# A change to a kernel

A Trainium2 kernel in raw Bass. Each change is traced through the code before it is run; then its result is given, and at the end why.

## The inputs

From the reference program:

~~~python
D_MODEL = 1024
BATCH = 1
SEQ = 256
DEPTH = 2
DA_HEADS = 4
DA_HEAD_DIM = 64
DA_V_DIM = 2 * DA_HEAD_DIM
ROPE_THETA = 500000.0
ROPE_ROT_DIM = DA_HEAD_DIM // 4
Q_BLOCK = 128
RET_HEADS = 4
RET_QK_DIM = 64
RET_V_DIM = 2 * RET_QK_DIM
RET_CHUNK = 128
RET_ROPE_THETA = 10000.0
DA_Q_W = DA_HEADS * 2 * DA_HEAD_DIM
DA_K_W = DA_HEADS * 2 * DA_HEAD_DIM
DA_V_W = DA_HEADS * DA_V_DIM
RET_Q_W = RET_HEADS * RET_QK_DIM
RET_K_W = RET_HEADS * RET_QK_DIM
RET_V_W = RET_HEADS * RET_V_DIM
RET_G_W = RET_V_W
GATE_W = 2 * D_MODEL
IN_W = DA_Q_W + DA_K_W + DA_V_W + RET_Q_W + RET_K_W + RET_V_W + RET_G_W + GATE_W
D_FF = 2816
N_EXPERTS = 8
TOP_K = 2
N_DENSE = (DEPTH + 1) // 2
N_MOE = DEPTH // 2
EPS = 1e-6
kernel_name = "hybrid_diffattn_retention_gated_moe"
_drawn_inputs = setup_inputs
def setup_inputs(seed: int = 0) -> dict:
    key = jax.random.key(seed)
    ks = jax.random.split(key, 24)
    f32 = jnp.float32
    def nrm(k, shape, fan_in):
        return jax.random.normal(k, shape, f32) * (fan_in ** -0.5)
    def gain(k, shape):
        return 1.0 + 0.05 * jax.random.normal(k, shape, f32)
    x = jax.random.normal(ks[0], (BATCH, SEQ, D_MODEL), f32)
    positions = jnp.broadcast_to(jnp.arange(SEQ, dtype=jnp.int32)[None, :], (BATCH, SEQ))
    return {
        "x": x,
        "positions": positions,
        "attn_norm": gain(ks[1], (DEPTH, D_MODEL)),
        "w_in": nrm(ks[2], (DEPTH, D_MODEL, IN_W), D_MODEL),
        "da_q_norm": gain(ks[3], (DEPTH, DA_HEAD_DIM)),
        "da_k_norm": gain(ks[4], (DEPTH, DA_HEAD_DIM)),
        "lam_q1": 0.1 * jax.random.normal(ks[5], (DEPTH, DA_HEAD_DIM), f32),
        "lam_k1": 0.1 * jax.random.normal(ks[6], (DEPTH, DA_HEAD_DIM), f32),
        "lam_q2": 0.1 * jax.random.normal(ks[7], (DEPTH, DA_HEAD_DIM), f32),
        "lam_k2": 0.1 * jax.random.normal(ks[8], (DEPTH, DA_HEAD_DIM), f32),
        "da_subln": gain(ks[9], (DEPTH, DA_V_DIM)),
        "w_proj_da": nrm(ks[10], (DEPTH, DA_V_W, D_MODEL), DA_V_W),
        "w_proj_ret": nrm(ks[11], (DEPTH, RET_V_W, D_MODEL), RET_V_W),
        "w_out": nrm(ks[12], (DEPTH, D_MODEL, D_MODEL), D_MODEL),
        "ffn_norm": gain(ks[13], (DEPTH, D_MODEL)),
        "dense_w1": nrm(ks[14], (N_DENSE, D_MODEL, D_FF), D_MODEL),
        "dense_w3": nrm(ks[15], (N_DENSE, D_MODEL, D_FF), D_MODEL),
        "dense_w2": nrm(ks[16], (N_DENSE, D_FF, D_MODEL), D_FF),
        "w_router": nrm(ks[17], (N_MOE, D_MODEL, N_EXPERTS), D_MODEL),
        "moe_w1": nrm(ks[18], (N_MOE, N_EXPERTS, D_MODEL, D_FF), D_MODEL),
        "moe_w3": nrm(ks[19], (N_MOE, N_EXPERTS, D_MODEL, D_FF), D_MODEL),
        "moe_w2": nrm(ks[20], (N_MOE, N_EXPERTS, D_FF, D_MODEL), D_FF),
    }
def setup_inputs(seed=0):
    import zlib
    import numpy as np
    out = dict(_drawn_inputs(seed))
    spreads = {}
    factors = {}
    for name, (base, spread) in spreads.items():
        noise = np.random.default_rng([zlib.crc32(name.encode()), seed]).standard_normal(out[name].shape)
        drawn = base * np.exp(spread * noise) if base else spread * noise
        out[name] = __import__('jax').numpy.asarray(drawn.astype(out[name].dtype))
    for name, factor in factors.items():
        out[name] = (out[name] * factor).astype(out[name].dtype)
    return out
~~~

## The kernel

This version passes the check below. Parts that the changes do not touch are left out, as marked.

~~~python
import math
from contextlib import ExitStack
import numpy as np
import concourse.bass as bass
from concourse import mybir
F32 = mybir.dt.float32
F32R = mybir.dt.float32r
I32 = mybir.dt.int32
U32 = mybir.dt.uint32
ALU = mybir.AluOpType
ACT = mybir.ActivationFunctionType
AX = mybir.AxisListType
P = 128
SEQ = 256
TT = SEQ // P
D = 1024
KC = D // P
DEPTH = 2
HEADS = 4
HD = 64
# ... lines 21 to 32 left out
UNIT = 2048
RAW, SPLIT = 6, 3
# ... lines 35 to 42 left out
MOE_BASE = MIX_BASE[1] + MIX_UNITS
OVER_BASE = MOE_BASE + E * FFN_UNITS
IN_ORDER = [0, 1, 3, 4, 5, 2, 6, 7, 8, 9]
ROOTS = 6
Y_ZERO = (E - 1) * P
# ... lines 48 to 53 stand in the diff
RIN = 13312
MIX_WORDS = RIN + HEADS * 384
def _columns(widths):
    at, out = 0, {}
    for name, w in widths:
        out[name] = (at, w)
        at += w
    return out, at
COLS, COLS_W = _columns([("g_attn", DEPTH * KC), ("ident", P), ("g_ffn", DEPTH * KC), ("g_sub", DEPTH),
# ... lines 63 to 69 stand in the diff
    i = np.arange(P)
    c = {}
    c["ident"] = np.eye(P)
    c["mask"] = np.where(i[None, :] <= i[:, None], 0.0, MASKED)
    lg = np.log1p(-np.exp2(-5.0 - np.arange(HEADS)))
    rel = np.arange(SEQ)[None, :] - i[:, None]
    dec = np.where(rel[:, None] >= 0, np.exp(lg[None, :, None] * np.maximum(rel, 0)[:, None]), 0.0)
    c["decay"] = (dec * HD ** -0.5).reshape(P, HEADS * SEQ)
    f = np.concatenate([1.0 / np.power(np.float32(th), np.arange(n, dtype=np.float32) / np.float32(n))
                        for th, n in ((DA_THETA, DA_HALF), (RET_THETA, RET_HALF))])
    c["freq"] = np.broadcast_to(f, (P, NF))
    c["iota"] = np.broadcast_to(i, (P, P))
    c["stack"] = (i[:, None] < 2 * E) & (i[:, None] % E == np.arange(E)[None, :])
    c["spare"] = X_SPARE + P * np.arange(2 * TT)[None, :] + i[:, None]
    c["before"] = i[:, None] < i[None, :]
    return {k: v.astype(np.float32) for k, v in c.items()}
def build(nc, x, xT, positions, units_d, zeros_d, cols_d, rows_d, out):
    ctx = ExitStack()
    with ctx:
        def sb(name, shape, dt=F32):
            return ctx.enter_context(nc.sbuf_tensor(name, shape, dt))
        def sem(name):
            return ctx.enter_context(nc.semaphore(name))
# ... lines 93 to 99 left out
        gT_h = over("gT_h", FC * SEQ, F32R)
        gT_l = over("gT_l", FC * SEQ, F32R)
# ... lines 102 to 105 left out
        hn_h = over("hn_h", TT * D, F32R)
        hn_l = over("hn_l", TT * D, F32R)
# ... lines 108 to 121 left out
        raw = sb("raw", [P, RAW, UNIT])
        wh = sb("wh", [P, SPLIT, UNIT], F32R)
        wl = sb("wl", [P, SPLIT, UNIT], F32R)
# ... lines 125 to 128 left out
        cols = sb("cols", [P, COLS_W])
        rows = sb("rows", [P, ROWS_W])
        ones = sb("ones", [P, P])
# ... lines 132 to 138 left out
        ident, mask, iota, before, freq, g_sub, stack, g_qk_t, spare = (
            col(n) for n in ("ident", "mask", "iota", "before", "freq", "g_sub", "stack", "g_qk_t", "spare"))
# ... lines 141 to 153 left out
        g_subs = sb("g_subs", [P, DEPTH])
        lamp = sb("lamp", [P, 2, DEPTH, HD])
        lams = sb("lams", [P, 2, DEPTH])
        lame = sb("lame", [P, 2, DEPTH])
        lamn = sb("lamn", [P, DEPTH])
        wr_hl = sb("wr_hl", [P, KC, 2 * E], F32R)
        lgT = sb("lgT", [2 * E, SEQ])
# ... lines 161 to 187 left out
        yrow = sb("yrow", [P, 2, TT])
        yidx = sb("yidx", [P, 2, TT], I32)
        xrow = sb("xrow", [P, 2, TT])
        xidx = sb("xidx", [P, 2, TT], I32)
# ... lines 192 to 203 stand in the diff
        hi_ready = sem("hi_ready")
        lo_ready = sem("lo_ready")
        unit_used = sem("unit_used")
        dchain = sem("dchain")
# ... lines 208 to 211 left out
        pool_const = sem("pool_const")
# ... lines 213 to 216 left out
        xt_hi = sem("xt_hi")
        xt_lo = sem("xt_lo")
# ... lines 219 to 300 left out
        class Units:
# ... lines 302 to 304 left out
            def at(self, const, per):
                return const if self.i is None else const + self.i * per
            def count(self, j):
                return self.at(self.base + j + 1, self.per)
            def before(self, j, n):
                c = self.base + j + 1 - n
                return None if self.i is None and c < 1 else self.at(c, self.per)
# ... lines 312 to 315 left out
            def landed(self, j):
# ... lines 317 to 322 left out
                return self.at(32 * c, 32 * (self.per // self.raw_slots))
        def load_unit(eng, U, j, n):
            v = U.before(j, U.raw_slots)
            if v is not None:
                eng.wait_ge(lo_ready, v)
            to = raw[:, U.raw_slot(j), :].rearrange("p (a n) -> p a n", a=2)
            for a, of in enumerate(unit_halves(n)):
                eng.dma_start(to[:, a, :], of).then_inc(landed[U.raw_slot(j)], 16)
        def split_hi(act, U, j):
            act.wait_ge(landed[U.raw_slot(j)], U.landed(j))
            v = U.before(j, SPLIT)
            if v is not None:
                act.wait_ge(unit_used, v)
            nc.scalar.activation(wh[:, U.split_slot(j), :], raw[:, U.raw_slot(j), :], ACT.Copy).then_inc(hi_ready, 1)
        def split_lo(dve, U, j):
            dve.wait_ge(hi_ready, U.count(j))
            v = U.before(j, SPLIT)
            if v is not None:
                dve.wait_ge(unit_used, v)
            s = U.split_slot(j)
            nc.vector.tensor_tensor(wl[:, s, :], raw[:, U.raw_slot(j), :], wh[:, s, :].bitcast(F32),
                                    ALU.subtract).then_inc(lo_ready, 1)
        def product(o, xh, xl, bh, bl, start, stop):
# ... lines 346 to 377 stand in the diff
                    between()
                for o, cols in outs:
                    last = product(o, xT[0][:, c, cols], xT[1][:, c, cols],
                                   wh[:, s, a * 512:(a + 1) * 512], wl[:, s, a * 512:(a + 1) * 512],
                                   start and a == 0, stop and a == len(chunks) - 1)
            last.then_inc(unit_used, 1)
        tok = [slice(t * P, (t + 1) * P) for t in range(TT)]
        gT3 = [g[:, :].rearrange("p (c n) -> p c n", c=FC) for g in (gT_h, gT_l)]
        moe_gT3 = [g[:, :].rearrange("p (c n) -> p c n", c=FC) for g in (moe_gT_h, moe_gT_l)]
        xs3 = xs[:, :].rearrange("p (t n) -> p t n", t=TT)
# ... lines 388 to 419 stand in the diff
                        sp.dma_start(cols[:, COLS_LAST:], cols_d[:, COLS_LAST:]).then_inc(decay_in, 16)
                if l == 0:
                    U = Units(DENSE_BASE)
                    for u in range(FFN_UNITS):
                        load_unit(sp, U, u, DENSE_BASE + u)
            U = Units(MOE_BASE)
            for j in range(E * FFN_UNITS):
                load_unit(sp, U, j, MOE_BASE + j)
            sp.wait_ge(table_ready, 1)
            n_over = sp.value_load(otab[0:1, 0:1], min_val=0, max_val=3)
            with sp.If(n_over > 0):
                with sp.Fori(0, n_over) as k:
                    e = sp.value_load(otab[0:1, bass.ds(k + 8, 1)], min_val=0, max_val=E - 1)
                    U = Units(OVER_BASE, k, FFN_UNITS, SPLIT)
                    for u in range(FFN_UNITS):
                        load_unit(sp, U, u, FFN_UNITS * e + (MOE_BASE + u))
            out_v = out[0].rearrange("(t p) d -> p t d", p=P)
            for n in range(2):
                sp.wait_ge(h_add, n_over * 4 + 6 + 2 * n)
                sp.dma_start(out_v[:, :, n * 512:(n + 1) * 512], h[:, :, n * 512:(n + 1) * 512]).then_inc(stored, 16)
            sp.wait_ge(stored, 32)
        @block.gpsimd
        def _(pool):
            nc.gpsimd.memset(nhalf[:, :], -0.5).then_inc(pool_const, 1)
            nc.gpsimd.memset(ones[:, :], 1.0).then_inc(pool_const, 1)
            pool.wait_ge(pool_const, 2)
# ... lines 446 to 450 left out
            for l in range(DEPTH):
# ... lines 452 to 455 left out
                zr4 = mx(ZR, 1024).rearrange("p (t g d) -> p t g d", t=TT, d=HD)
# ... lines 457 to 468 left out
                tt(mx(ZG, 1024), mx(ZG, 1024), mx(SGA, 1024), ALU.mult).then_inc(silu_ready, 1)
# ... lines 470 to 476 left out
            pool.wait_ge(unit_used, MIX_BASE[1] + MIX_UNITS)
# ... lines 478 to 485 left out
            def send_rows():
# ... lines 487 to 489 left out
                for t in range(TT):
                    for a in range(2):
                        pool.indirect_dma_start(x_d[:, :], bass.IndirectOffsetOnAxis(ap=xidx[:, a, t:t + 1], axis=0),
                                                back[t][:, 0:D], None).then_inc(x_sent, 16)
            def load_rows(k):
# ... lines 495 to 498 left out
                for b in range(2):
                    pool.dma_start(back[2 + b][:, 0:D], x_d[(2 * k + b) * P:(2 * k + b + 1) * P, :]).then_inc(x_back, 16)
# ... lines 501 to 507 left out
            pool.wait_ge(y_sent, 16 * E)
            for t in range(TT):
                for a in range(2):
                    pool.indirect_dma_start(back[2 * t + a][:, 0:D], None, y_d[:, :],
                                            bass.IndirectOffsetOnAxis(ap=yidx[:, a, t:t + 1], axis=0))\
# ... lines 513 to 531 stand in the diff
                        c = 2 * r + a
                        ins = nc.scalar.activation(XT_h[:, c, :], hT(n, c), ACT.Copy, scale=gain[:, c:c + 1])
                    ins.then_inc(xt_hi, 1)
            def squares(n, to=xs3):
                if n == 0:
# ... lines 537 to 546 left out
            def lambda_exps():
                act.wait_ge(lam_sum, 1)
                nc.scalar.activation(lame[:, :, :], lams[:, :, :], ACT.Exp).then_inc(lam_exp, 1)
                nc.scalar.activation(wr_hl[:, :, 0:E], wr, ACT.Copy).then_inc(wr_hi, 1)
            def mixers(l):
# ... lines 552 to 567 stand in the diff
                e0 = mx(ZR, 1024).rearrange("p (c h n) -> p c h n", c=2, h=HEADS)
                e1 = mx(ZQK, 2048).rearrange("p (c h n) -> p c h n", c=2, h=HEADS)
                def evac(g):
                    act.wait_ge(unit_used, U.count(2 * g + 1))
                    if g == 0:
                        act.wait_ge(rs_ready, ROOTS * l + 1)
                    for t in range(TT):
                        acc = ps[:, 2 * (g % 2) + t, :]
                        if g < 2:
                            to = mx(ZQK + t * 1024 + g * 512, 512)
                        elif g < 6:
                            to = mx((ZR, ZRV, ZG, ZV)[g - 2] + t * 512, 512)
                        else:
                            to = mx((SGA, SGB)[(g - 6) // 2] + t * 1024 + (g % 2) * 512, 512)
                        if g < 2:
                            at = t * 1024 + g * 512
                            nc.scalar.activation(xs[:, at:at + 512], acc, ACT.Square, scale=rn[:, t:t + 1])
                        if g == 4:
                            nc.scalar.activation(mx(SGA + t * 512, 512), acc, ACT.Sigmoid, scale=rn[:, t:t + 1])
                        ins = nc.scalar.activation(to, acc, ACT.Copy if g < 6 else ACT.Sigmoid, scale=rn[:, t:t + 1])
                    ins.then_inc(in_evac, 1)
                def zt_copy(r):
                    act.wait_ge(zt_tr, 6 * l + r + 1)
                    nc.scalar.activation(qkT[:, r] if r < 4 else retT[:, r - 4], ps[:, 4 + r % 4, :], ACT.Copy,
                                         scale=g_qk_t[:, 2 * l + r // 2:2 * l + r // 2 + 1] if r < 4 else 1.0)\
                        .then_inc(zt_cp, 1)
                def exps(k):
                    act.wait_ge(nb_ready, 3 * l + k + 1)
                    for c in range(2):
                        for hd in ((0, 1), (2, 3), (0, 1, 2, 3))[k]:
                            t, n = (1, SEQ) if k < 2 else (0, P)
# ... lines 599 to 606 left out
                def pd_copy(r):
                    act.wait_ge(pd_tr, 3 * l + r + 1)
                    nc.scalar.activation(pdT[:, r], ps[:, (4, 5, 5)[r], :], ACT.Copy).then_inc(pd_cp, 1)
# ... lines 610 to 615 left out
                def out_squares(t):
                    act.wait_ge(da_o, 2 * l + 2 - t)
                    nc.scalar.activation(mx(RETT + t * 512, 512), ps[:, 5 - t, :], ACT.Square).then_inc(osq, 1)
                def yt(r):
                    act.wait_ge(yt_tr, 4 * l + r + 1)
                    c = 2 * (r % 2)
                    nc.scalar.activation((YR_h if r < 2 else XT_h)[:, c:c + 2, :],
                                         ps[:, (6, 7, 4, 5)[r], :].rearrange("p (a n) -> p a n", a=2),
                                         ACT.Copy, scale=1.0 if r < 2 else g_subs[:, l:l + 1]).then_inc(yt_hi, 1)
# ... lines 625 to 674 left out
            def dense():
                def sigm(j):
                    act.wait_ge(unit_used, Units(DENSE_BASE).count(2 * j + 1))
# ... lines 678 to 712 left out
            nc.scalar.activation(lgT[:, :], ps[0:2 * E, 0, 0:SEQ], ACT.Copy).then_inc(lgt_cp, 1)
# ... lines 714 to 731 left out
            def rows_hi(k, r):
                act.wait_ge(xr_tr, 4 * (k - 1) + r + 1)
                nc.scalar.activation(XT_h[:, 2 * r:2 * r + 2, :], ps[:, 6 + r % 2, :].rearrange("p (c n) -> p c n", c=2),
                                     ACT.Copy).then_inc(xr_hi, 1)
            def sigm(p, U, j0, s):
                z, _, width, _ = gate_places(s)
                act.wait_ge(unit_used, U.count(j0 + 4 * s + 1))
                act.wait_ge(g_half, pieces_done(p, s) - 1)
                nc.scalar.activation(moe_sgm[:, 0:width], z, ACT.Sigmoid).then_inc(sig_done, 1)
            def hi(p, s):
                _, _, width, chunks = gate_places(s)
# ... lines 743 to 746 left out
            def expert(p, b, U, j0, last_split, next_rows, first=None, scatter=None):
# ... lines 748 to 779 left out
                nc.scalar.activation(xs3[:, b, 0:512], ps[:, 2, :], ACT.Copy).then_inc(y_cp, 1)
                act.wait_ge(unit_used, U.count(j0 + FFN_UNITS - 1))
                nc.scalar.activation(xs3[:, b, 512:D], ps[:, 3, :], ACT.Copy).then_inc(y_cp, 1)
# ... lines 783 to 795 left out
        def _(pe):
            def transpose(o, i):
                return nc.tensor.transpose(o, i, ident)
            def norm_T(n, half):
                pe.wait_ge(h_half, 2 * (n - 1) + half + 1)
# ... lines 801 to 807 left out
            def mixers(l):
# ... lines 809 to 826 left out
                def ret_scores(hd):
                    part = slice((hd % 2) * HD, (hd % 2 + 1) * HD)
# ... lines 829 to 833 left out
                def da_scores(k):
                    t = 1 if k < 2 else 0
                    n = P * (t + 1)
                    for hd in ((0, 1), (2, 3), (0, 1, 2, 3))[k]:
                        a = hd % 2 if k < 2 else hd
                        for c in range(2):
                            part = slice(c * HD, (c + 1) * HD)
# ... lines 841 to 872 left out
                for n in range(2 * IN_GROUPS):
                    g, half = divmod(n, 2)
                    if n < 2 and 2 * l + n > 0:
                        pe.wait_ge(xt_lo, 8 * l + 2 * n + 2)
                    if half == 0 and g >= 2:
                        pe.wait_ge(in_evac, IN_GROUPS * l + g - 1)
                    outs = [(ps[:, 2 * (g % 2) + t, :], tok[t]) for t in range(TT)]
# ... lines 880 to 929 left out
                def mt(half):
                    pe.wait_ge(m_ready, 2 * l + half + 1)
# ... lines 932 to 951 left out
                for u in range(4):
                    n, half = divmod(u, 2)
                    if u < 2:
                        pe.wait_ge(mt_lo, 4 * l + 2 * u + 2)
                    outs = [(ps[:, 2 * n + t, :], tok[t]) for t in range(TT)]
# ... lines 957 to 959 left out
            def dense():
# ... lines 961 to 971 left out
                for j in range(SLICES):
                    if j >= 2:
                        pe.wait_ge(g_ready, j - 1)
                    outs = [(ps[:, 2 * (j % 2) + t, :], tok[t]) for t in range(TT)]
                    for half in range(2):
                        if j == 0:
                            pe.wait_ge(xt_lo, 4 + 2 * half + 2)
                            pe.wait_ge(h_half, 1)
                        late = (lambda: norm_T(1, 1)) if j == 0 and half == 0 else None
                        gemm_unit(pe, U, 2 * j + half, outs, (XT_h, XT_l), range(4 * half, 4 * half + 4),
                                  half == 0, half == 1, late)
# ... lines 983 to 991 left out
                pe.wait_ge(lo_ready, U.count(FFN_UNITS - 1))
                for n in range(2):
                    for u in (SLICES - 2, SLICES - 1):
                        s = U.split_slot(2 * SLICES + u)
                        for a in range(2):
                            b = slice(a * D + n * 512, a * D + (n + 1) * 512)
                            for banks, cols in down_outs:
                                last = product(ps[:, banks[n], :], gT3[0][:, 2 * u + a, cols], gT3[1][:, 2 * u + a, cols],
                                               wh[:, s, b], wl[:, s, b], False, u == SLICES - 1 and a == 1)
                            if n == 1 and u == SLICES - 2 and a == 0:
                                norm_T(2, 0)
                        if n == 1:
                            last.then_inc(unit_used, 1)
                    if n == 0:
                        last.then_inc(down_half, 1)
            def down_unit(pe, U, j, outs, gT, u, halves=None):
                pe.wait_ge(lo_ready, U.count(j))
# ... lines 1009 to 1012 left out
                for a, n in steps:
                    b = slice(a * D + n * 512, a * D + (n + 1) * 512)
                    for banks, cols in outs:
                        last = product(ps[:, banks[n], :], gT[0][:, 2 * u + a, cols], gT[1][:, 2 * u + a, cols],
                                       wh[:, s, b], wl[:, s, b], u == 0 and a == 0, u == SLICES - 1 and a == 1)
# ... lines 1018 to 1023 stand in the diff
            pe.wait_ge(wr_lo, 1)
            for c in range(KC):
                if c == 0:
                    pe.wait_ge(xt_lo, 14)
                    pe.wait_ge(h_half, 5)
                if c == KC // 2:
                    norm_T(3, 1)
                    pe.wait_ge(xt_lo, 16)
                for a, xT in enumerate((XT_h, XT_l)):
                    last = nc.tensor.matmul(ps[0:2 * E, 0, 0:SEQ], wr_hl[:, c, :], xT[:, c, :],
                                            start=c == 0 and a == 0, stop=c == KC - 1 and a == 1)
# ... lines 1035 to 1042 left out
            pe.wait_ge(pool_const, 2)
            nc.tensor.matmul(ps[:, 1, 0:2 * E].rearrange("p (t e) -> p t e", t=TT), before, routed[:, :, :],
                             start=True, stop=False)
            nc.tensor.matmul(ps[:, 1, E:2 * E], ones[:, :], routed[:, 0, :], start=False, stop=True)\
                .then_inc(ranked, 1)
            def gather(sels, base, part):
                pe.wait_ge(sel_ready, sels)
                pe.wait_ge((hn_hi, hn_lo)[part], 1)
                for r in range(4 * part, 4 * part + 4):
# ... lines 1052 to 1054 left out
                    for a in range(2):
                        c = 2 * (r % 4) + a
                        for t in range(TT):
                            last = nc.tensor.matmul(ps[:, 6 + r % 2, a * SEQ:(a + 1) * SEQ],
                                                    hn[:, t, c * P:(c + 1) * P], sel_r[:, t * SEQ:(t + 1) * SEQ],
# ... lines 1060 to 1095 left out
            def expert(p, b, U, j0, first, x_ready, next_rows, scatter_at=None):
# ... lines 1097 to 1100 left out
                for j in range(2 * SLICES):
                    s, k = divmod(j, 4)
                    z1, z3, _, _ = gate_places(s)
# ... lines 1104 to 1147 left out
        def _(dve):
# ... lines 1149 to 1156 left out
            def ask_root(cols, scale):
                ts(ssq[:, cols], ssq[:, cols], scale, EPS, ALU.mult, ALU.add).then_inc(ms_ready, 1)
# ... lines 1159 to 1161 left out
            def small_tables():
# ... lines 1163 to 1170 left out
                c2 = float((np.array([turn - c1], np.float32).view(np.uint32) & np.uint32(0xFFFFF000)).view(np.float32)[0])
# ... lines 1172 to 1188 left out
            def lambda_sums():
                link(tt(lamp[:, :, :, :], lamv[:, 0::2], lamv[:, 1::2], ALU.mult))
                reduce(lams[:, :, :], lamp[:, :, :, :], AX.X, ALU.add).then_inc(lam_sum, 1)
                for l in range(DEPTH):
                    ts(g_subs[:, l:l + 1], g_sub[:, l:l + 1], 1.0 - lambda_init(l), None, ALU.mult)
            def small_tables_end():
                dve.wait_ge(lam_exp, 1)
                link(tt(lamn[:, :], lame[:, 1], lame[:, 0], ALU.subtract))
                for l in range(DEPTH):
                    ins = ts(lamn[:, l:l + 1], lamn[:, l:l + 1], -lambda_init(l), None, ALU.add)
                link(ins)
                dve.wait_ge(wr_hi, 1)
                tt(wr_hl[:, :, E:2 * E], wr, wr_hl[:, :, 0:E].bitcast(F32), ALU.subtract).then_inc(wr_lo, 1)
            split_to = [0]
            def split_until(U, j):
# ... lines 1204 to 1211 stand in the diff
                        ins = stt(XT_l[:, c, :], hT(n, c), gain[:, c:c + 1],
                                  XT_h[:, c, :].bitcast(F32), ALU.mult, ALU.subtract)
                    ins.then_inc(xt_lo, 1)
            def norm_factors(n):
                dve.wait_ge(sq_done, 2 * n + 2)
                ts(ssq[:, 0:TT], ssq[:, 0:TT], 1.0 / D, EPS, ALU.mult, ALU.add).then_inc(ms_ready, 1)
                roots[0] += 1
            def turn_tables(l):
                dve.wait_ge(sin_ready, 1)
                shape = [P, TT, 2, DA_HALF]
                for k, (v, at) in enumerate(((cos, 0), (sin, DA_HALF), (sin, 0), (cos, DA_HALF))):
                    ins = tt(turn_t[:, l, k], v[:, :, 0:DA_HALF].unsqueeze(2).to_broadcast(shape),
                             g_qk[:, l, :, at:at + DA_HALF].unsqueeze(1).to_broadcast(shape), ALU.mult)
                link(ins)
            def rotate(l, zq4):
# ... lines 1227 to 1229 left out
                for a in range(2):
                    g = slice(8 * a, 8 * a + 8)
# ... lines 1232 to 1237 left out
                link(ins)
                tt(zq4[:, :, :, 0:DA_HALF], tmp[0], tmp[1], ALU.subtract)
                return tt(zq4[:, :, :, DA_HALF:2 * DA_HALF], tmp[2], tmp[3], ALU.add)
            def mixers(l):
# ... lines 1242 to 1257 stand in the diff
                zq4 = zq.rearrange("p (t g d) -> p t g d", t=TT, d=HD)
                rin = mx(RIN, HEADS * 384).rearrange("p (h n) -> p h n", h=HEADS)
                ya = xs[:, 0:1024].rearrange("p (t h n) -> p t h n", t=TT, h=HEADS)
                ro = ps[:, 6:8, :].rearrange("p b (h n) -> p (b h) n", h=HEADS)
                def decay_scores(hd):
                    dve.wait_ge(ret_s, 4 * l + hd + 1)
                    bank = 4 + hd % 2
                    tt(rin[:, hd, 0:SEQ], ps[:, bank, 0:SEQ], decay[:, hd, :], ALU.mult)
                    tt(rin[:, hd, SEQ:384], ps[:, bank, SEQ:384], decay[:, hd, 0:P], ALU.mult).then_inc(ret_w, 1)
                def maxima(k):
                    dve.wait_ge(da_s, 3 * l + k + 1)
                    b, m = (6, 6, 4)[k], (2, 2, 4)[k]
                    for c in range(2):
                        sc = ps[:, b + c, :].rearrange("p (h n) -> p h n", h=m)
                        diag = sc[:, :, P:SEQ] if k < 2 else sc
# ... lines 1273 to 1275 left out
                    cols = slice(2 * k, 2 * k + 2) if k < 2 else slice(0, 4)
                    mv = mxs[:, t, :].rearrange("p (c h) -> p c h", c=2)[:, :, cols]
                    nv = nbs[:, t, :].rearrange("p (c h) -> p c h", c=2)[:, :, cols]
                    link(reduce(mv, ps[:, b:b + 2, :].rearrange("p c (h n) -> p c h n", h=m), AX.X, ALU.max))
                    ts(nv, mv, -DA_SCALE, None, ALU.mult).then_inc(nb_ready, 1)
                def probabilities(t):
                    e, n = ((mx(ZR, 1024), P), (mx(ZQK, 2048), SEQ))[t]
# ... lines 1283 to 1294 left out
                def retention_output():
# ... lines 1296 to 1305 left out
                    tt(xs[:, 1024:2048], xs[:, 1024:2048], mx(ZG, 1024), ALU.mult).then_inc(yr_ready, 1)
                def out_root(t):
                    dve.wait_ge(osq, 2 * l + 2 - t)
                    cols = slice(8 + 4 * t, 12 + 4 * t)
                    link(reduce(ssq[:, cols], mx(RETT + 512 * t, 512).rearrange("p (h n) -> p h n", h=HEADS),
                                AX.X, ALU.add))
                    link(tt(ssq[:, cols], ssq[:, cols], rsq[:, t, :], ALU.mult))
                    ask_root(cols, 1.0 / VD)
# ... lines 1314 to 1318 left out
                def yt(r):
                    dve.wait_ge(yt_hi, 4 * l + r + 1)
                    c = slice(2 * (r % 2), 2 * (r % 2) + 2)
# ... lines 1322 to 1325 left out
                for n in range(2 * IN_GROUPS):
                    if n == 0 and l > 0:
                        norm_lo(2 * l, 1, gain)
# ... lines 1329 to 1333 left out
                        lambda_sums()
                    if l == 0 and n == 11:
                        small_tables_end()
                    if n == 5:
# ... lines 1338 to 1344 stand in the diff
                        rotate(l, zq4).then_inc(zqk_ready, 1)
                    if n == 12:
                        dve.wait_ge(decay_in, 16)
                        maxima(0)
# ... lines 1349 to 1377 left out
                def gate_proj(u):
                    n = u // 2
                    gate = mx(SGA if u % 2 else SGB, 2048)
                    gate = gate.rearrange("p (t n) -> p t n", t=TT)[:, :, n * 512:(n + 1) * 512]
                    dve.wait_ge(unit_used, U.count(2 * IN_GROUPS + u))
# ... lines 1383 to 1396 left out
                def add_h(n):
                    dve.wait_ge(unit_used, U.count(2 * IN_GROUPS + 4 + 2 * n + 1))
# ... lines 1399 to 1415 left out
            def dense():
                U = Units(DENSE_BASE)
                def g(j):
# ... lines 1419 to 1422 left out
                    at = [slice((b + t) * 256, (b + t + 1) * 256) for t in range(TT)]
# ... lines 1424 to 1452 left out
                for n in range(2):
                    if n == 0:
                        dve.wait_ge(down_half, 1)
                    else:
                        dve.wait_ge(unit_used, U.count(FFN_UNITS - 1))
# ... lines 1458 to 1477 left out
            tt(xs3, h[:, :, :], g_moe.unsqueeze(1).to_broadcast([P, TT, D]), ALU.mult).then_inc(hg_ready, 1)
# ... lines 1479 to 1527 left out
            def gate(p, s):
                z, _, width, _ = gate_places(s)
# ... lines 1530 to 1532 left out
            def up(p, U, j0, s):
                _, v, width, _ = gate_places(s)
                dve.wait_ge(unit_used, U.count(j0 + min(4 * s + 3, 2 * SLICES - 1)))
                dve.wait_ge(g_half, pieces_done(p, s))
                tt(moe_gbuf[:, 0:width], v, moe_gbuf[:, 0:width], ALU.mult).then_inc(g_ready, 1)
            def lo(p, s):
                _, _, width, chunks = gate_places(s)
# ... lines 1540 to 1625 left out
def unit_order(inp):
# ... lines 1627 to 1644 left out
    def ffn(w1, w3, w2, wide):
        w1, w3, w2 = rows_by_chunk(w1), rows_by_chunk(w3), rows_by_chunk(w2)
        for s in range(wide):
            for w in (w1, w3):
                for half in range(2):
                    unit([w[half * 4 + c][:, s * 512:(s + 1) * 512] for c in range(4)])
        for j in range(2 * wide, SLICES):
            at = slice(j * 256, (j + 1) * 256)
            for half in range(2):
                unit([np.concatenate([w1[half * 4 + c][:, at], w3[half * 4 + c][:, at]], 1) for c in range(4)])
        for c in range(0, FC, 2):
            unit([w2[c][:, 0:512], w2[c][:, 512:D], w2[c + 1][:, 0:512], w2[c + 1][:, 512:D]])
    mixer(0)
    ffn(inp["dense_w1"][0], inp["dense_w3"][0], inp["dense_w2"][0], 0)
    mixer(1)
    for e in range(E):
        ffn(inp["moe_w1"][0][e], inp["moe_w3"][0][e], inp["moe_w2"][0][e], WIDE)
    assert len(order) == OVER_BASE
    return np.stack(order)
def packed(inp):
    def chunked(g):
        return g.reshape(DEPTH, KC, P).transpose(2, 0, 1).reshape(P, DEPTH * KC)
    c = tables()
    c["g_attn"], c["g_ffn"] = chunked(inp["attn_norm"]), chunked(inp["ffn_norm"])
    c["g_sub"] = inp["da_subln"].T
    g = np.stack([inp["da_q_norm"], inp["da_k_norm"]], 1)
    g = np.concatenate([np.ones_like(g[:, :, :2 * DA_HALF]), g[:, :, 2 * DA_HALF:]], 2)
    c["g_qk_t"] = np.concatenate([g, g], 2).reshape(2 * DEPTH, P).T
    c["wr"] = inp["w_router"][0].reshape(KC, P, E).transpose(1, 0, 2).reshape(P, KC * E)
    r = {"g_qk": np.stack([inp["da_q_norm"], inp["da_k_norm"]], 1),
         "lam": np.stack([inp[n] for n in ("lam_q1", "lam_k1", "lam_q2", "lam_k2")]),
         "g_moe": inp["ffn_norm"][DEPTH - 1]}
    cols = np.concatenate([c[n] for n in COLS], axis=1)
    rows = np.concatenate([r[n].reshape(1, -1) for n in ROWS], axis=1)
    assert cols.shape == (P, COLS_W) and rows.shape == (1, ROWS_W)
    return np.ascontiguousarray(cols), np.ascontiguousarray(rows)
def kernel(**inputs):
    import concourse.bacc as bacc
    from concourse.bass_utils import run_bass_kernel_spmd
    nc = bacc.Bacc("TRN2", target_bir_lowering=False, num_devices=1)
# ... lines 1685 to 1691 stand in the diff
        arrays[f"in_{name}"] = a
        args.append(nc.dram_tensor(f"in_{name}", a.shape, mybir.dt.from_np(a.dtype), kind="ExternalInput").ap())
    args.append(nc.dram_tensor("out", (1, SEQ, D), F32, kind="ExternalOutput").ap())
    build(nc, *args)
    r = run_bass_kernel_spmd(nc, [arrays], core_ids=[0])
    return r.results[0]["out"]
~~~

## The check

Each version is built for the chip and then run in the instruction-level simulator with its race detector on. The run must end, and the outputs must be finite and agree with the reference within bounds. A version can fail by a data race, a semaphore race, a deadlock, NaN or inf, wrong values, a read of memory that it has not written, or a refusal by the build. The simulator fills memory that was never written with NaN and refuses most reads of bytes that still belong to an earlier tile.

## Change 1, to the kernel above

~~~diff
--- before.py
+++ after.py
@@ -48,6 +48,7 @@
 X_SPARE = E * P
 PROJ_BANK = [0, 2, 6, 2]
 AHEAD = 2
+WARM = 9
 ZQK, ZV, ZR, ZRV, ZG = 0, 2048, 3072, 4096, 5120
 SGA, SGB = 6144, 8192
 QKT, RETT = 10240, 12288
@@ -63,7 +64,7 @@
                          ("g_qk_t", 2 * DEPTH), ("spare", 2 * TT),
                          ("freq", NF), ("mask", P), ("iota", P), ("before", P), ("wr", KC * E),
                          ("stack", E), ("decay", HEADS * SEQ)])
-COLS_FIRST = DEPTH * KC
+XT_PARTS = [0, KC + 2 * SEQ, KC + 4 * SEQ, KC + KC * SEQ]
 COLS_LAST = COLS["decay"][0]
 ROWS, ROWS_W = _columns([("g_qk", 2 * DEPTH * HD), ("lam", 4 * DEPTH * HD), ("g_moe", D)])
 def tables():
@@ -192,12 +193,11 @@
         nover = sb("nover", [P, 1])
         otab = sb("otab", [P, 16], I32)
         ps = ctx.enter_context(nc.psum_tensor("ps", [P, 8, 512], F32))
-        first_in = sem("first_in")
         consts_in = sem("consts_in")
         decay_in = sem("decay_in")
-        xT_in = [sem(f"xT_in{n}") for n in range(2)]
+        xT_in = [sem(f"xT_in{n}") for n in range(3)]
         x_in = sem("x_in")
-        first_half = [sem(f"first_half{u}") for u in range(2)]
+        first_part = [sem(f"first_part{n}") for n in range(3)]
         hi_first = sem("hi_first")
         lo_first = sem("lo_first")
         landed = [sem(f"landed{s}") for s in range(RAW)]
@@ -346,32 +346,30 @@
             nc.tensor.matmul(o, xh, bh, start=start, stop=False)
             nc.tensor.matmul(o, xh, bl, start=False, stop=False)
             return nc.tensor.matmul(o, xl, bh, start=False, stop=stop)
+        def first_unit(pe, outs, xT):
+            for pair in range(2):
+                pe.wait_ge(xt_hi, pair + 1)
+                for a in (2 * pair, 2 * pair + 1):
+                    pe.wait_ge(*((hi_first, a + 1) if pair == 0 else (hi_ready, 1)))
+                    for o, cols in outs:
+                        nc.tensor.matmul(o, xT[0][:, a, cols], wh[:, 0, a * 512:(a + 1) * 512], start=a == 0, stop=False)
+                pe.wait_ge(*((lo_first, 1) if pair == 0 else (lo_ready, 1)))
+                for a in (2 * pair, 2 * pair + 1):
+                    for o, cols in outs:
+                        nc.tensor.matmul(o, xT[0][:, a, cols], wl[:, 0, a * 512:(a + 1) * 512], start=False, stop=False)
+                pe.wait_ge(xt_lo, pair + 1)
+                for a in (2 * pair, 2 * pair + 1):
+                    for o, cols in outs:
+                        last = nc.tensor.matmul(o, xT[1][:, a, cols], wh[:, 0, a * 512:(a + 1) * 512],
+                                                start=False, stop=False)
+            last.then_inc(unit_used, 1)
         def gemm_unit(pe, U, j, outs, xT, chunks, start, stop, between=None):
             first = U.i is None and U.base + j < 2
             s = U.split_slot(j)
-            early = first and j == 0
-            if early:
-                pe.wait_ge(xt_hi, 2)
-                pe.wait_ge(hi_first, 1)
-                for a in (0, 1):
-                    for o, cols in outs:
-                        nc.tensor.matmul(o, xT[0][:, a, cols], wh[:, s, a * 512:(a + 1) * 512],
-                                         start=a == 0, stop=False)
-                pe.wait_ge(lo_first, 1)
-                for a in (0, 1):
-                    for o, cols in outs:
-                        nc.tensor.matmul(o, xT[0][:, a, cols], wl[:, s, a * 512:(a + 1) * 512],
-                                         start=False, stop=False)
-                pe.wait_ge(xt_lo, 2)
-                for a in (0, 1):
-                    for o, cols in outs:
-                        nc.tensor.matmul(o, xT[1][:, a, cols], wh[:, s, a * 512:(a + 1) * 512],
-                                         start=False, stop=False)
-            else:
-                pe.wait_ge(*((lo_first, j + 1) if first else (lo_ready, U.count(j))))
+            if first and j == 0:
+                return first_unit(pe, outs, xT)
+            pe.wait_ge(*((lo_first, j + 1) if first else (lo_ready, U.count(j))))
             for a, c in enumerate(chunks):
-                if early and a < 2:
-                    continue
                 if a == 2 and first:
                     pe.wait_ge(lo_ready, j + 1)
                 if a == 2 and between is not None:
@@ -388,32 +386,38 @@
         def mx(off, words):
             return mix[:, off:off + words]
         def hT(n, c):
-            return mx(ZQK + c * SEQ, SEQ) if n == 0 else ps[:, 4 + c // 2, (c % 2) * SEQ:(c % 2 + 1) * SEQ]
+            return mx(ZQK + KC + c * SEQ, SEQ) if n == 0 else ps[:, 4 + c // 2, (c % 2) * SEQ:(c % 2 + 1) * SEQ]
         block = ctx.enter_context(nc.Block())
         @block.sync
         def _(sp):
-            def load_xT(half):
-                sp.dma_start(mx(ZQK + half * D, D).rearrange("p (c n) -> p c n", c=4),
-                             xT[:, 4 * half:4 * half + 4, :]).then_inc(xT_in[half], 16)
+            def load_xT(part):
+                at = XT_PARTS[part]
+                sp.dma_start(mx(ZQK + at, XT_PARTS[part + 1] - at), xT[:, at:XT_PARTS[part + 1]]).then_inc(xT_in[part], 16)
             load_xT(0)
             for l in range(DEPTH):
                 U = Units(MIX_BASE[l])
                 for u in range(MIX_UNITS):
                     if l == 0 and u < 2:
                         s0, s1 = unit_halves(u)
-                        sp.dma_start(raw[:, u, 0:1024], s0).then_inc(first_half[u], 16)
+                        if u == 0:
+                            for c in range(2):
+                                sp.dma_start(raw[:, u, c * 512:(c + 1) * 512], s0[:, c * 512:(c + 1) * 512])\
+                                    .then_inc(first_part[c], 16)
+                            load_xT(1)
+                        else:
+                            sp.dma_start(raw[:, u, 0:1024], s0).then_inc(first_part[2], 16)
                         for c in range(2):
                             sp.dma_start(raw[:, u, 1024 + c * 512:1536 + c * 512], s1[:, c * 512:(c + 1) * 512])\
                                 .then_inc(landed[u], 16)
                         if u == 0:
-                            load_xT(1)
+                            load_xT(2)
                         continue
                     load_unit(sp, U, u, MIX_BASE[l] + u)
                     if l == 0 and u == 2:
                         sp.dma_start(h[:, :, :], x[0].rearrange("(t p) d -> p t d", p=P)).then_inc(x_in, 16)
                     if l == 0 and u == 3:
                         sp.dma_start(pos_i[:, :], positions).then_inc(consts_in, 16)
-                        sp.dma_start(cols[:, COLS_FIRST:COLS_LAST], cols_d[:, COLS_FIRST:COLS_LAST])\
+                        sp.dma_start(cols[:, 0:COLS_LAST], cols_d[:, 0:COLS_LAST])\
                             .then_inc(consts_in, 16)
                         sp.dma_start(rows[:, :], rows_d.to_broadcast([P, ROWS_W])).then_inc(consts_in, 16)
                     if l == 0 and u == 5:
@@ -513,19 +517,17 @@
                         .then_inc(y_back, 16)
         @block.scalar
         def _(act):
-            act.dma_start(cols[:, 0:COLS_FIRST], cols_d[:, 0:COLS_FIRST]).then_inc(first_in, 16)
             act.wait_ge(pool_const, 1)
             nc.scalar.activation(mu[:, 0:1], nhalf[:, 0:1], ACT.Copy)
-            act.wait_ge(first_in, 16)
             split_to = [0]
             def split_until(U, j):
                 while split_to[0] <= U.base + j:
                     split_hi(act, Units(0), split_to[0])
                     split_to[0] += 1
-            def norm_hi(n, half, gain):
-                for r in (2 * half, 2 * half + 1):
+            def norm_hi(n, half, gain, parts=(0, 1)):
+                for r in (2 * half + part for part in parts):
                     if n == 0:
-                        act.wait_ge(xT_in[half], 16)
+                        act.wait_ge(xT_in[min(r, 2)], 16)
                     else:
                         act.wait_ge(xt_tr, 4 * (n - 1) + r + 1)
                     for a in range(2):
@@ -552,16 +554,21 @@
                 U = Units(MIX_BASE[l])
                 gain = g_attn[:, l, :]
                 if l == 0:
-                    norm_hi(0, 0, gain)
+                    first = mx(ZQK, KC)
                     for u in range(2):
-                        act.wait_ge(first_half[u], 16)
-                        nc.scalar.activation(wh[:, u, 0:UNIT // 2], raw[:, u, 0:UNIT // 2], ACT.Copy)\
-                            .then_inc(hi_first, 1)
+                        if u == 0:
+                            norm_hi(0, 0, first, (0,))
+                        for c in range(2 - u):
+                            at = slice(c * 512, (c + 1) * 512) if u == 0 else slice(0, UNIT // 2)
+                            act.wait_ge(first_part[2 * u + c], 16)
+                            nc.scalar.activation(wh[:, u, at], raw[:, u, at], ACT.Copy).then_inc(hi_first, 1)
+                        if u == 0:
+                            norm_hi(0, 0, first, (1,))
                         act.wait_ge(landed[u], 32)
                         nc.scalar.activation(wh[:, u, UNIT // 2:], raw[:, u, UNIT // 2:], ACT.Copy)\
                             .then_inc(hi_ready, 1)
                         if u == 0:
-                            norm_hi(0, 1, gain)
+                            norm_hi(0, 1, first)
                     split_to[0] = 2
                 qkT = mx(QKT, 2048).rearrange("p (r n) -> p r n", r=4)
                 retT = mx(RETT, 1024).rearrange("p (r n) -> p r n", r=2)
@@ -1018,6 +1025,11 @@
                     if halves is not None and (a, n) == (1, 0):
                         last.then_inc(halves, 1)
                 last.then_inc(unit_used, 1)
+            def warm_up():
+                pe.wait_ge(pool_const, 2)
+                for _ in range(WARM):
+                    nc.tensor.matmul(ps[:, 7, 0:P], ones[:, :], ones[:, :], start=True, stop=True)
+            warm_up()
             mixers(0)
             dense()
             mixers(1)
@@ -1204,8 +1216,8 @@
                 while split_to[0] <= U.base + j:
                     split_lo(dve, Units(0), split_to[0])
                     split_to[0] += 1
-            def norm_lo(n, half, gain):
-                for r in (2 * half, 2 * half + 1):
+            def norm_lo(n, half, gain, parts=(0, 1)):
+                for r in (2 * half + part for part in parts):
                     dve.wait_ge(xt_hi, 4 * n + r + 1)
                     for a in range(2):
                         c = 2 * r + a
@@ -1242,16 +1254,20 @@
                 U = Units(MIX_BASE[l])
                 gain = g_attn[:, l, :]
                 if l == 0:
-                    norm_lo(0, 0, gain)
+                    first = mx(ZQK, KC)
                     for u in range(2):
-                        dve.wait_ge(hi_first, u + 1)
+                        if u == 0:
+                            norm_lo(0, 0, first, (0,))
+                        dve.wait_ge(hi_first, u + 2)
                         tt(wl[:, u, 0:UNIT // 2], raw[:, u, 0:UNIT // 2], wh[:, u, 0:UNIT // 2].bitcast(F32),
                            ALU.subtract).then_inc(lo_first, 1)
+                        if u == 0:
+                            norm_lo(0, 0, first, (1,))
                         dve.wait_ge(hi_ready, u + 1)
                         tt(wl[:, u, UNIT // 2:], raw[:, u, UNIT // 2:], wh[:, u, UNIT // 2:].bitcast(F32),
                            ALU.subtract).then_inc(lo_ready, 1)
                         if u == 0:
-                            norm_lo(0, 1, gain)
+                            norm_lo(0, 1, first)
                     split_to[0] = 2
                 zq = mx(ZQK, 2048)
                 zq32 = zq.rearrange("p (g d) -> p g d", d=HD)
@@ -1338,7 +1354,7 @@
                         dve.wait_ge(in_evac, IN_GROUPS * l + 2)
                         link(reduce(ssq[:, 0:32], xs[:, :].rearrange("p (g d) -> p g d", d=HD), AX.X, ALU.add))
                         ask_root(slice(0, 32), 1.0 / HD)
-                    if n == 7 and l == 0:
+                    if n == 6 and l == 0:
                         turn_tables(0)
                         turn_tables(1)
                     if n == 8:
@@ -1685,7 +1701,8 @@
     arrays, args = {}, []
     inp = {n: np.ascontiguousarray(a) for n, a in inputs.items()}
     cols, rows = packed(inp)
-    xT = np.ascontiguousarray(inp["x"][0].T.reshape(KC, P, SEQ).transpose(1, 0, 2))
+    xT = inp["x"][0].T.reshape(KC, P, SEQ).transpose(1, 0, 2).reshape(P, KC * SEQ)
+    xT = np.concatenate([inp["attn_norm"][0].reshape(KC, P).T, xT], 1).astype(np.float32)
     tensors = [("x", inp["x"]), ("xT", xT), ("positions", np.ascontiguousarray(inp["positions"].reshape(TT, P).T))]
     tensors += [("units", unit_order(inp)), ("zeros", np.zeros((P, D), np.float32)), ("cols", cols), ("rows", rows)]
     for name, a in tensors:
~~~

### Trace

1. Hunks in order.
 - Constants: `WARM = 9` is new. `XT_PARTS` = [0, 520, 1032, 2056] replaces `COLS_FIRST`.
 - Semaphores: `first_in` goes, `xT_in` becomes three, and `first_part` (three) replaces `first_half`.
 - PE: `first_unit` takes unit 0 out of `gemm_unit`.
 - `hT(0, c)` moves up by KC = 8 words.
 - SP: xT comes in three parts, unit 0's first half in two DMAs, and cols as one DMA from column 0.
 - ACT: the gain DMA and its wait go. `norm_hi` gains `parts`, and the layer-0 gain is `mx(ZQK, KC)`.
 - PE: `warm_up` writes bank 7.
 - DVE: the same regrouping, with `hi_first` u + 2. `turn_tables` moves from n 7 to n 6.
 - Host: xT is [128, 2056] with the gains in front.

2. Do xT and the gains land where they are read? The host puts `attn_norm[0].reshape(KC, P).T`, [128, 8], first; column c is the gain of chunk c, as `chunked` lays it out. Chunk c sits at 8 + 256c. Part 0 holds words 0..519 (gains, chunks 0 and 1), part 1 holds 520..1031 (chunks 2 and 3), part 2 holds 1032..2055 (chunks 4 to 7). ACT waits `xT_in[min(r, 2)]` at 16: r = 0, 1, 2, 3 give parts 0, 1, 2, 2. Each semaphore gets one DMA of 16, so no partial completions mix. The gains are covered by r = 0's wait, and DVE reads them after `xt_hi` 1. Source and destination widths are 520, 512 and 1024 on both sides. These match.

3. Chunk 7 now ends at word 2056, eight words into ZV = 2048. Can something write those words, or the gains at 0..7, before the last reader? `evac(0)` writes ZQK after `unit_used` 2. Unit 1 on PE waits `xt_lo` 2*1 + 2 = 4, and DVE gives the fourth increment after its r = 3 reads. ACT's own reads precede through `xt_hi` 4. So `evac(0)` is ordered behind both, and `evac(5)`, the writer of ZV, comes later still. The scratch of `small_tables` and the first Pool lines of the layer loop are left out. A DVE writer placed in the n loop would follow all ACT reads by `xt_hi`. No printed writer is early.

4. Unit 0's weights. SP puts raw words 0:512 on `first_part[0]`, 512:1024 on `first_part[1]`, and the second half on `landed[0]` with two DMAs, total 32. Unit 1's first half uses `first_part[2]`. ACT waits `first_part[2 * u + c]`: u = 0 gives 0 and 1; u = 1, with `range(1)`, gives 2. `hi_first` therefore runs 1, 2 for unit 0 and 3 for unit 1. DVE waits u + 2 = 2 and 3, which fits its full 1024-word subtract. `lo_first` becomes 1 and 2, and `gemm_unit` for j = 1 waits `lo_first` 2. Counts agree.

5. PE in `first_unit`. Pair 0: `xt_hi` 1 covers chunks 0 and 1; a = 0 waits `hi_first` 1 and a = 1 waits 2, each before the matching 512 words of `wh`. `lo_first` 1 covers `wl` 0:1024, and `xt_lo` 1 covers XT_l chunks 0 and 1. Pair 1: `xt_hi` 2 gives chunks 2 and 3, `hi_ready` 1 gives words 1024:2048, then `lo_ready` 1 and `xt_lo` 2. Every operand has its wait.

6. Accumulation: `start=a == 0` fires once for each of banks 0 and 1, in pair 0. Pair 1 has a = 2, 3, so False. All three products for all four chunks are present: 12 matmuls per bank. Stop stays False because unit 1 closes the group. `unit_used` rises once, on the last matmul. The Trainium skill, in "TensorE: Matmul & The Clock Gate", says matmuls complete in program order, so that one increment covers all.

7. Does the new order make a cycle? ACT: XT r = 0, wh c0, wh c1, XT r = 1, wh upper half, XT r = 2 and 3, then unit 1. These wait on DMAs only, besides `pool_const`. DVE: lo r = 0 (`xt_hi` 1), wl first half (`hi_first` 2), lo r = 1 (`xt_hi` 2), wl upper (`hi_ready` 1), lo r = 2, 3, then `hi_first` 3. Each matches an ACT step not waiting on DVE. SP issues all parts before `load_unit` waits on anything. No cycle. Raw slot 0 is refilled after the required `lo_ready` count, and that increment sits behind both DVE reads; ACT's reads were waited for through `hi_first` 2 and `hi_ready` 1.

8. Removed wait `first_in`: who now covers columns 0:16 of `cols`? Layer 0 no longer reads them in `norm_hi`/`norm_lo`. Layer 1's gain lies in the DMA counted by `consts_in`, still three DMAs, 48 in all. The waits on `consts_in` are in lines left out. The DVE chain through the constant tables, `lam_sum` and `lambda_exps` precedes layer 1 on ACT; it reads `g_sub` and `wr` from the same cols DMA, so whatever orders those reads orders this one.

9. `warm_up`: does it read written data, and is bank 7 free? `pool_const` 2 follows both Pool memsets, and `ones` is [128, 128] fp32. The output is [128, 128] at bank 7, 512 bytes, legal. Each matmul starts and stops its own group. The wait is on Pool, whose first two instructions wait on nothing. The visible next users of bank 7 (`zt_copy` r = 3, `maxima`, retention) read after later PE writes. The Trainium skill's page "PSUM — Partial Sum Buffer" says a `first_mm` clears the bits in that bank only, so banks 0 and 1 are untouched, and the next group in bank 7 starts after the warm-up in PE order. No engine reads bank 7 meanwhile in the printed code.

10. `turn_tables` at n = 6 waits `sin_ready`. Could ACT's sines sit behind something that needs DVE past n = 6? The ACT placement and the `split_until` lead in DVE's loop are left out. The n = 5 block already waits `in_evac` 2, so ACT has passed `evac(1)`. A stall would need sines placed after an ACT wait for later DVE work, such as an evacuation needing a unit that DVE has not split. With `AHEAD = 2` defined, splits probably lead, but the printed lines do not show it. Its data, `g_qk` and cos/sin, go to `turn_t`, whose printed reader, rotate, still comes at n = 8 or later. This stays open as the only possible deadlock.

11. Host and early return: `xT` is float32 and contiguous after concatenate, and SP slices it in two dimensions. `gemm_unit` drops `between` for unit 0; the call is not printed, but a layer-0 unit-0 `norm_T` would have no earlier norm to transpose. `s0[:, c * 512:...]` mirrors the existing slicing of `s1`.

12. Weighing: no certain fault appears. The riskiest new access is the xT tail and gains in ZQK/ZV, closed by `pe.wait_ge(xt_lo, 8 * l + 2 * n + 2)` before unit 1 and by `evac`'s `unit_used` wait. The residual risk is the `sin_ready` wait moved to n = 6, against unseen ACT order. The forecast is a pass.

Verdict before the run: it passes the check (chance of passing: 84 in 100).

### Result

The version passed the check. It also gave the right result on a Trainium2 chip.

## Why change 1 passed

A near version failed with a semaphore race:

~~~text
SemaphoreRace: Activation (I-1811) waits for semaphore $106 first_half0 >= 16, which can be met by SP (I-72) (incremented it to 16) and also by SP (I-73) (incremented it to 32): on hardware the wait may pass after either.
~~~

From that version to this one:

~~~diff
--- before.py
+++ after.py
@@ -198,5 +198,5 @@
         xT_in = [sem(f"xT_in{n}") for n in range(3)]
         x_in = sem("x_in")
-        first_half = [sem(f"first_half{u}") for u in range(2)]
+        first_part = [sem(f"first_part{n}") for n in range(3)]
         hi_first = sem("hi_first")
         lo_first = sem("lo_first")
@@ -403,8 +403,8 @@
                             for c in range(2):
                                 sp.dma_start(raw[:, u, c * 512:(c + 1) * 512], s0[:, c * 512:(c + 1) * 512])\
-                                    .then_inc(first_half[u], 16)
+                                    .then_inc(first_part[c], 16)
                             load_xT(1)
                         else:
-                            sp.dma_start(raw[:, u, 0:1024], s0).then_inc(first_half[u], 16)
+                            sp.dma_start(raw[:, u, 0:1024], s0).then_inc(first_part[2], 16)
                         for c in range(2):
                             sp.dma_start(raw[:, u, 1024 + c * 512:1536 + c * 512], s1[:, c * 512:(c + 1) * 512])\
@@ -561,5 +561,5 @@
                         for c in range(2 - u):
                             at = slice(c * 512, (c + 1) * 512) if u == 0 else slice(0, UNIT // 2)
-                            act.wait_ge(first_half[u], 16 * c + 16)
+                            act.wait_ge(first_part[2 * u + c], 16)
                             nc.scalar.activation(wh[:, u, at], raw[:, u, at], ACT.Copy).then_inc(hi_first, 1)
                         if u == 0:
~~~

The place that could most easily have broken is unit 0's first half, which now arrives by two DMAs while ACT copies each 512-word piece as soon as it lands. What keeps it right is one semaphore per piece: SP raises `first_part[c]`, unit 1 uses `first_part[2]`, and ACT waits `act.wait_ge(first_part[2 * u + c], 16)`. Each semaphore gets one increment of 16, so 16 can only mean that its own piece has landed.

The near version raised `first_half[u]` from both DMAs and waited `16 * c + 16`. The message names this: the wait for `first_half0 >= 16` can be met by SP (I-72) or by SP (I-73). The second piece could thus release the read of words 0:512. The rule is in the message and in the DMA page: two DMAs in flight on one semaphore can fill each other's count, and completion is not FIFO per issuing engine. The page's partial completions make this a real hazard on the chip; no chip run of the near version is shown.

`landed[u]` also takes two DMAs, but ACT waits for the full 32, which needs both.

The trace in hindsight. Step 4 decided it: it paired each piece with its own semaphore and counted `hi_first` 1, 2, 3. Step 2 gave the reason for xT only ("no partial completions mix"); step 4 ended on "Counts agree" without stating why these two pieces may not share a semaphore.

Step 9's list of bank 7 users holds: `evac` reads `2 * (g % 2) + t`, banks 0 to 3, while `zt_copy` takes `4 + r % 4`, so r = 3 is bank 7. Its "512 bytes" is the size of the warm-up output in each partition, which fits the 2 KiB bank.

Steps 3, 8 and 10 rested on left-out lines. The pass settles step 10's `sin_ready` doubt and step 8's `consts_in` doubt.

To carry over. When one DMA is split so that a consumer can start on the first piece, check that each piece waited for separately has its own semaphore; a shared one is sound only for a wait on the full total, or where each increment that the wait does not count is ordered after the wait or after the increments that it counts.
